# A change to a kernel

A Trainium2 kernel in Tile for eight cores. Each change is traced through the code before it is run; then its result is given, and at the end why.

## The inputs

From the reference program:

~~~python
D_MODEL = 1024
BATCH = 1
SEQ = 1024
DEPTH = 1
CHUNK = 64
Q_BLOCK = 128
HEAD_DIM = 64
A_HEADS = 4
A_VDIM = 2 * HEAD_DIM
B_HEADS = 8
B_LEFT_CHUNKS = 8
B_BAND = (B_LEFT_CHUNKS + 1) * CHUNK
B_REL_CLIP = 128
C_HEADS = 8
T5_BUCKETS = 32
T5_MAX_DIST = 2048
N_BRANCH = 3
A_QK_W = A_HEADS * 2 * HEAD_DIM
A_V_W = A_HEADS * A_VDIM
B_W = B_HEADS * HEAD_DIM
C_W = C_HEADS * HEAD_DIM
IN_WIDTH = 2 * A_QK_W + A_V_W + 3 * B_W + 3 * C_W + C_HEADS + N_BRANCH * D_MODEL
D_FF = -(-8 * D_MODEL // (3 * 256)) * 256
RMS_EPS = 1e-6
NEG_INF = -1e30
kernel_name = "hybrid_gated_diff_band_forget_block"
_drawn_inputs = setup_float32
def setup_float32(seed: int = 0) -> dict:
    key = jax.random.key(0)
    ks = jax.random.split(key, 20)
    f32 = jnp.float32
    nrm = lambda k, shape, s: jax.random.normal(k, shape, f32) * s
    return {
        "x": nrm(ks[0], (BATCH, SEQ, D_MODEL), 1.0),
        "norm_mix_g": 1.0 + nrm(ks[1], (DEPTH, D_MODEL), 0.05),
        "w_in": nrm(ks[2], (DEPTH, D_MODEL, IN_WIDTH), D_MODEL ** -0.5),
        "b_forget": jax.random.uniform(ks[3], (DEPTH, C_HEADS), f32, 2.0, 6.0),
        "diff_lambda": nrm(ks[4], (DEPTH, 4, HEAD_DIM), 0.1),
        "diff_subln_g": 1.0 + nrm(ks[5], (DEPTH, A_VDIM), 0.05),
        "t5_table": nrm(ks[6], (T5_BUCKETS, A_HEADS), 0.5),
        "b_rel_table": nrm(ks[7], (DEPTH, B_REL_CLIP + CHUNK, B_HEADS), 0.5),
        "w_br_a": nrm(ks[8], (DEPTH, A_V_W, D_MODEL), A_V_W ** -0.5),
        "w_br_b": nrm(ks[9], (DEPTH, B_W, D_MODEL), B_W ** -0.5),
        "w_br_c": nrm(ks[10], (DEPTH, C_W, D_MODEL), C_W ** -0.5),
        "w_out": nrm(ks[11], (DEPTH, D_MODEL, D_MODEL), D_MODEL ** -0.5),
        "norm_ffn_g": 1.0 + nrm(ks[12], (DEPTH, D_MODEL), 0.05),
        "w_gate_up": nrm(ks[13], (DEPTH, D_MODEL, 2 * D_FF), D_MODEL ** -0.5),
        "w_down": nrm(ks[14], (DEPTH, D_FF, D_MODEL), D_FF ** -0.5),
        "final_norm_g": 1.0 + nrm(ks[15], (D_MODEL,), 0.05),
    }
def setup_float32(seed=0):
    import zlib
    import numpy as np
    out = dict(_drawn_inputs(seed))
    spreads = {}
    factors = {'diff_lambda': 50.801}
    for name, (base, spread) in spreads.items():
        noise = np.random.default_rng([zlib.crc32(name.encode()), seed]).standard_normal(out[name].shape)
        drawn = base * np.exp(spread * noise) if base else spread * noise
        out[name] = __import__('jax').numpy.asarray(drawn.astype(out[name].dtype))
    for name, factor in factors.items():
        out[name] = (out[name] * factor).astype(out[name].dtype)
    return out
def setup_inputs():
    return {k: jnp.asarray(v).astype(jnp.bfloat16) for k, v in setup_float32(0).items()}
~~~

## The kernel

This version passes the check below. Lines that stand in the diff are not repeated here, as marked.

~~~python
import numpy as np
import ml_dtypes
import concourse.bass as bass
import concourse.tile as tile
from concourse import mybir
from concourse.kernels.custom_comms.operand import get_peer_info
from concourse.libnrt import PhysicalAddress, logical_to_physical_core_id
F32 = mybir.dt.float32
BF = mybir.dt.bfloat16
ACT = mybir.ActivationFunctionType
OP = mybir.AluOpType
P = 128
S = 1024
D = 1024
DC = 8
NT = 8
DFF = 2816
BIG = 1e30
EPS = 1e-6
ALL8 = ("core_a", "core_b", "hbm")
GROUPS = [list(range(8))]
RING = 13
def input_shard_spec():
    return {
# ... lines 25 to 31 stand in the diff
    base = arm.logical - rank
    pas = [
        PhysicalAddress.from_phys(
            logical_to_physical_core_id(base + r, arm.node_id_4, trn_type="TRN2"), node_id=arm.node_id_4
        )
        for r in range(8)
    ]
    return rank, [None] + [get_peer_info(pas[r], pas[0]) for r in range(1, 8)]
def t5_onehot():
    nb = 16
    max_exact = 8
    rel = np.arange(1152) - 1023
    n = np.abs(rel)
    nf = np.maximum(n, 1).astype(np.float32)
    large = max_exact + (
        np.log(nf / np.float32(max_exact)) / np.float32(np.log(2048 / max_exact)) * np.float32(nb - max_exact)
    ).astype(np.int32)
    large = np.minimum(large, nb - 1)
    bucket = np.where(rel > 0, nb, 0) + np.where(n < max_exact, n, large)
    oh = np.zeros((32, 1152), np.float32)
    oh[bucket, np.arange(1152)] = 1.0
    return oh.astype(ml_dtypes.bfloat16)
def kernel(tc, ins, outs):
    nc = tc.nc
    out = outs[0]
    pe, dve, act, pool, sp_ = nc.tensor, nc.vector, nc.scalar, nc.gpsimd, nc.sync
    w_in = ins["w_in"][:, :, :].rearrange("o (k p) c -> p (o k) c", p=P)
    pid_sp = nc.sync.partition_id()
    ident_np = np.eye(P, dtype=np.float32)
    cb = np.zeros((P, 3 * P), np.float32)
    cb[:, 0:P] = ident_np
    cb[:, P:2 * P] = ident_np[::-1]
    cb[:, 2 * P:][np.arange(P)[:, None] < np.arange(P)[None, :]] = BIG
    tri_np = np.triu(np.ones((P, P), np.float32)).view(ml_dtypes.bfloat16)
    cb_d = nc.inline_tensor(np.concatenate([cb.astype(ml_dtypes.bfloat16), tri_np], axis=1), name="cb_c")
    oh_d = nc.inline_tensor(t5_onehot(), name="t5oh_c")
    vrow_d = nc.dram_tensor("vrow", [1, 2048], BF)
    from contextlib import ExitStack
    with ExitStack() as es:
        const = es.enter_context(tc.sbuf_pool(name="const", bufs=1))
        ring = es.enter_context(tc.sbuf_pool(name="ring", bufs=RING))
        ps = es.enter_context(tc.psum_pool(name="ps", bufs=1))
        work = es.enter_context(tc.sbuf_pool(name="work", bufs=2))
        fes = es.enter_context(ExitStack())
        front = fes.enter_context(tc.sbuf_pool(name="front", bufs=1))
        ees = es.enter_context(ExitStack())
        early = ees.enter_context(tc.sbuf_pool(name="early", bufs=1, side="right"))
# ... lines 79 to 101 stand in the diff
        kA = front.tile([P, S], BF, name="kA")
        qB = front.tile([P, S], BF, name="qB")
        qC = front.tile([P, S], BF, name="qC")
        dve.memset(qA[64:128, :], 0.0)
# ... lines 106 to 128 stand in the diff
        wtiles = {}
        wdmas = []
        def sync_after(a, b):
            tc.add_manual_dep(a.ins, b.ins.name,
                              mybir.DependencyInfo(mybir.DependencyClass.Sync, mybir.DependencyReason.DATA),
                              reason="order of transfers")
        def wload(key, shape, src, lag=2):
            t = ring.tile([P, 4096], BF, name=f"w_{key}", tag="w")
            v = t[:, 0:shape[0] * shape[1]].rearrange("p (a b) -> p a b", a=shape[0])
            ins_ = nc.sync.dma_start(out=v, in_=src)
            if not wdmas:
                sync_after(ins_, cc.last_trigger)
            if len(wdmas) >= lag:
                sync_after(ins_, wdmas[-lag])
            wdmas.append(ins_)
            wtiles[key] = v
# ... lines 145 to 151 stand in the diff
            return [nc.sync.dma_start(out=dst, in_=w_in[:, :, bass.ds(col, n)], allow_slow_non_contiguous=True)
                    for dst, col, n in items]
        slices((wa[:, :, 0:64], p64, 64), (wa[:, :, 64:128], 512 + p64, 64),
# ... lines 155 to 172 stand in the diff
            for n in ("a", "c", "b"):
                wload(f"br{n}", (4, 1024), ins["w_br_" + n][:, :, :].rearrange("o (k p) c -> p (o k) c", p=P))
            wo_d = ins["w_out"][:, :, :].rearrange("o (k p) c -> p (o k) c", p=P)
            for h in range(2):
                wload(f"out{h}", (8, 512), wo_d[:, :, h * 512:(h + 1) * 512])
            gu_d = ins["w_gate_up"][:, :, :].rearrange("o (k p) c -> p (o k) c", p=P)
            for j in range(6):
                n = 512 if j < 5 else 256
                wload(f"gt{j}", (8, n), gu_d[:, :, j * 512:j * 512 + n])
                wload(f"up{j}", (8, n), gu_d[:, :, DFF + j * 512:DFF + j * 512 + n])
            wd_d = ins["w_down"][:, :, :].rearrange("o (k p) c -> p (o k) c", p=P)
# ... lines 184 to 225 stand in the diff
            if flip[0]:
                if scale is None:
                    act.copy(dst, src)
                else:
                    act.activation(dst, src, ACT.Identity, scale=scale)
            else:
                if scale is None:
                    dve.tensor_copy(dst, src)
                else:
                    dve.tensor_scalar(dst, src, scale, None, OP.mult)
        va = work.tile([P, 1024], BF, name="va", tag="pb", bufs=3)
        vb = work.tile([P, 1024], BF, name="vb", tag="pb", bufs=3)
        vps = psS("vps")
        vps2 = psG("vps2")
        for n0 in (0, 512):
            pe.matmul(vps[0:1, n0:n0 + 512], t5c[:], oh[:, n0:n0 + 512], start=True, stop=True)
        pe.matmul(vps2[0:1, 0:128], t5c[:], oh[:, 1024:1152], start=True, stop=True)
        act.activation(va[0:1, :], vps[0:1, :], ACT.Copy, scale=-1.0)
        act.activation(vb[0:1, 0:128], vps2[0:1, 0:128], ACT.Copy, scale=-1.0)
        vbb = vb[0:1, 128:896]
        with tc.issue_after(hsc.ins):
            dve.tensor_scalar(vbb[:, 0:511], brow[0:1, 0:1].to_broadcast([1, 511]), -1.0, None, OP.mult)
            dve.tensor_scalar(vbb[:, 511:703], brow[0:1, :], -1.0, None, OP.mult)
            dve.tensor_scalar(vbb[:, 703:768], brow[0:1, 191:192].to_broadcast([1, 65]), -1.0, None, OP.mult)
        nc.sync.dma_start(out=vrow_d[:, 0:1024], in_=va[0:1, :])
        nc.sync.dma_start(out=vrow_d[:, 1024:1920], in_=vb[0:1, 0:896])
        TA = const.tile([P, 1024], BF, name="TA")
        TB = const.tile([P, 640], BF, name="TB")
        vflat = vrow_d[:, :]
        H1 = work.tile([P, 1024], BF, name="H1", tag="pt", bufs=3)
        H2 = work.tile([P, 1024], BF, name="H2", tag="pt", bufs=3)
        nc.sync.dma_start(out=H1[:], in_=bass.AP(vflat.tensor, 0, [[1, P], [1, 1024]]))
        nc.sync.dma_start(out=H2[:, 0:640], in_=bass.AP(vflat.tensor, 1152, [[1, P], [1, 640]]))
        load_rest()
        kBC = front.tile([P, S], BF, name="kBC")
        vv = front.tile([P, NT, 256], BF, name="vv")
        gT = const.tile([P, 3, 8, P], BF, name="gT")
        def gate(b, h):
            pg = psG("pg")
            wt = wtiles[f"g{b}{h}"]
            for c in range(4):
                for k in range(DC):
                    pe.matmul(pg[:, c * P:(c + 1) * P], wt[:, k, c * P:(c + 1) * P], ho[:, k, :],
                              start=(k == 0), stop=(k == DC - 1))
            act.activation(gT[:, b, h * 4:(h + 1) * 4, :], pg[:].rearrange("p (a b) -> p a b", a=4), ACT.Tanh, scale=0.5)
        def sevac(dst, src, scale, eng):
            if eng == 0:
                act.activation(dst, src, ACT.Copy, scale=scale)
# ... lines 274 to 289 stand in the diff
        act.activation(qB[0:64, :], pq[0:64, :], ACT.Copy, scale=-0.125)
# ... lines 291 to 300 stand in the diff
        dve.tensor_copy(TA[:], hps[:])
        hps2 = psS("hps2")
        pe.matmul(hps2[:, 0:512], flipi, H2[:, 0:512], start=True, stop=True)
        pe.matmul(hps2[:, 512:640], flipi, H2[:, 512:640], start=True, stop=True)
        act.copy(TB[:], hps2[:, 0:640])
        pool.memset(TA[0:64, 960:1024], BIG)
        pool.memset(TB[0:64, 576:640], BIG)
        pool.memset(TB[64:128, 0:64], BIG)
# ... lines 309 to 334 stand in the diff
        jobs = [0]
        def attend(br, i):
            lo = max(0, i - 4) if br == "b" else 0
            nb = i + 1 - lo
            w = nb * P
            k0 = lo * P
            q, kk = {"a": (qA, kA), "b": (qB, kBC), "c": (qC, kBC)}[br]
            sp = psS("sp")
            for c in range(0, w, 512):
                n = min(512, w - c)
                last = c + n == w
                pe.matmul(sp[:, c:c + n], q[:, i * P:(i + 1) * P], kk[:, k0 + c:k0 + c + n],
                          start=True, stop=not (last and br == "c"))
                if last and br == "c":
                    pe.matmul(sp[:, w - P:w], ident, cmask, start=False, stop=True)
            if br == "a":
                t = TA[:, 1024 - w:1024]
            elif br == "b":
                t = TB[:, 640 - w:640]
            else:
                t = cbc[:, 0:w]
            sb = work.tile([P, 1024], F32, name="sb", tag="sb", bufs=2)
            mn = work.tile([P, 1], F32, name="mn", tag="mn", bufs=4)
            dve.tensor_tensor_reduce(sb[:, 0:w], t, sp[:, 0:w], 1.0, 3.0e38, OP.add, OP.min, mn[:])
            pb = work.tile([P, 1024], BF, name="pb", tag="pb", bufs=3)
# ... lines 360 to 366 stand in the diff
            pt = work.tile([P, 1024], BF, name="pt", tag="pt", bufs=3)
            dve.tensor_copy(pt[:, 0:w], tp[:, 0:w])
            v0, vn = {"a": (0, 128), "b": (128, 64), "c": (192, 64)}[br]
            po = psO("po")
            for j in range(nb):
                pe.matmul(po[:, 0:vn], pt[:, j * P:(j + 1) * P], vv[:, lo + j, v0:v0 + vn],
                          start=(j == 0), stop=(j == nb - 1))
            dst = {"a": sA, "b": sB, "c": sC}[br]
            act.activation(dst[:, i, :], po[:, 0:vn], ACT.Identity, scale=rl[:])
# ... lines 376 to 388 stand in the diff
        dlv = dl[:].rearrange("p (a b) -> p a b", a=4)
        dve.tensor_tensor(lt[:].rearrange("p (a b) -> p a b", a=2), dlv[:, 0::2, :], dlv[:, 1::2, :], OP.mult)
        dve.reduce_sum(ld[:], lt[:].rearrange("p (a b) -> p a b", a=2), axis=mybir.AxisListType.X)
        act.activation(ld[:], ld[:], ACT.Exp)
# ... lines 393 to 399 stand in the diff
        orr = late.tile([P, 4], F32, name="orr")
# ... lines 401 to 413 stand in the diff
        srcs = {"a": oan[:].rearrange("p a b -> p (a b)"), "b": rB[:].rearrange("p a b -> p (a b)"),
                "c": rC[:].rearrange("p a b -> p (a b)")}
        mT = late.tile([P, 8, P], BF, name="mT")
        acc = late.tile([P, 2, 512], F32, name="acc")
        for step, (bi, n) in enumerate(((0, "a"), (2, "c"), (1, "b"))):
            tp = psG("otp")[:].bitcast(BF)
            for j in range(4):
                pe.transpose(tp[:, j * P:(j + 1) * P], srcs[n][:, j * P:(j + 1) * P], ident)
            o = late.tile([P, 4, P], BF, name=f"oT{n}")
# ... lines 423 to 429 stand in the diff
                        pe.matmul(pb_[:, c * P:(c + 1) * P], wt[:, k, cc_ * P:(cc_ + 1) * P], o[:, k, :],
                                  start=(k == 0), stop=(k == 3))
                gsl = gT[:, bi, h * 4:(h + 1) * 4, :].rearrange("p a b -> p (a b)")
                if step == 0:
                    dve.scalar_tensor_tensor(acc[:, h, :], gsl, 1.0, pb_[:], OP.add, OP.mult)
                else:
                    t = work.tile([P, 512], F32, name="mt", tag="th", bufs=2)[:]
                    dve.scalar_tensor_tensor(t, gsl, 1.0, pb_[:], OP.add, OP.mult)
                    dst = acc[:, h, :] if step == 1 else mT[:, h * 4:(h + 1) * 4, :].rearrange("p a b -> p (a b)")
                    dve.tensor_tensor(dst, acc[:, h, :], t, OP.add)
        fes.close()
        last = es.enter_context(tc.sbuf_pool(name="last", bufs=1, reuse_waits="tile"))
        x1 = late.tile([P, D], F32, name="x1")
        x1b = work.tile([P, D], BF, name="x1b", tag="pb", bufs=3)
        x1j = work.tile([P, D], BF, name="x1j", tag="pb", bufs=3)
# ... lines 445 to 450 stand in the diff
                for k in range(4 * kk_, 4 * kk_ + 4):
                    pe.matmul(pout[:, h * 512:(h + 1) * 512], mT[:, k, :], wtiles[f"out{h}"][:, k, :], start=(k == 0), stop=(k == DC - 1))
        for h in range(2):
            sl = slice(h * 512, (h + 1) * 512)
            dve.scalar_tensor_tensor(x1b[:, sl], pout[:, sl], 0.5, xo[:, sl], OP.mult, OP.add)
            tp = (psT("tpf") if h == 0 else psO("tqf")[:].bitcast(BF))
            for k in range(4):
                pe.transpose(tp[:, k * P:(k + 1) * P], x1b[:, h * 512 + k * P:h * 512 + (k + 1) * P], ident)
            if h == 0:
                dve.tensor_tensor(h2T[:, 0:4, :], tp[:, 0:512].rearrange("p (a b) -> p a b", a=4),
                                  gcol[:, 8:12].unsqueeze(2).to_broadcast([P, 4, P]), OP.mult)
            else:
                for k in range(4):
                    act.activation(h2T[:, 4 + k, :], tp[:, k * P:(k + 1) * P], ACT.Identity, scale=gcol[:, 12 + k:13 + k])
        for h in range(2):
# ... lines 466 to 475 stand in the diff
        aT = late.tile([P, 22, P], BF, name="aT")
# ... lines 477 to 487 stand in the diff
                    for c in range(nch):
                        for k in range(*ks):
                            pe.matmul(dst[:, c * P:(c + 1) * P], wt[:, k, c * P:(c + 1) * P], h2T[:, k, :],
                                      start=(k == 0), stop=(k == DC - 1))
            if j == 0:
                pe.matmul(rps[:, 0:P], onesf[:], rdg[:], start=True, stop=True)
                act.copy(rb[:], rps[:, 0:P])
            gu = work.tile([P, 1024], F32, name="gu", tag="sb", bufs=2)
            th = work.tile([P, 512], F32, name="th", tag="th", bufs=2)
            g3 = gu[:, 0:w].rearrange("p (a b) -> p a b", b=P)
            u3 = gu[:, 512:512 + w].rearrange("p (a b) -> p a b", b=P)
            rbx = rbb.to_broadcast([P, nch, P])
            dve.tensor_tensor(g3, pg[:, 0:w].rearrange("p (a b) -> p a b", b=P), rbx, OP.mult)
            act.activation(th[:, 0:w], gu[:, 0:w], ACT.Tanh, scale=0.5)
            dve.tensor_tensor(u3, pu[:, 0:w].rearrange("p (a b) -> p a b", b=P), rbx, OP.mult)
# ... lines 503 to 535 stand in the diff
~~~

## The check

Each version is built for the chip and then run in the instruction-level simulator with its race detector on. The run must end, and the outputs must be finite and agree with the reference within bounds. A version can fail by a data race, a semaphore race, a deadlock, NaN or inf, wrong values, a read of memory that it has not written, or a refusal by the build. The simulator fills memory that was never written with NaN and refuses most reads of bytes that still belong to an earlier tile. Tile gives a tile its slot at its first write; tiles of one tag take their slots in the order in which the code first writes them, while other ready work may be reordered; a deadlock over slots is found when the kernel is built. The race detector takes semaphore waits and drains, with what follows from them, as order. Queue order serves between TensorE's matmuls and transposes, except in the row-tile case below; on another engine it does not order a compute instruction's write after an earlier compute instruction's read, whatever the distance. It also counts as data races, when nothing orders them, two engines on one PSUM bank and 32-partition quadrant, reads included; two matmuls from different row tiles of one tiling mode into one bank and quadrant; and two Pool instructions in which different Q7 cores both read or both write the same 16 partitions, the cores being counted from each operand's start partition. A wait on an engine's compute instruction covers its earlier compute instructions. Most reads of SBUF or PSUM bytes last written under another tensor's name are refused, padding included.

## Change 1, to the kernel above

~~~diff
--- before.py
+++ after.py
@@ -25,7 +25,6 @@
         "x": (None, ALL8, None),
         "t5_table": (None, ("core_a", "core_b")),
         "b_rel_table": (None, None, ALL8),
-        "b_forget": (None, ALL8),
     }
 def root_peers(arm):
     rank = arm.logical % 8
@@ -79,23 +78,27 @@
         def psS(name):
             return ps.tile([P, 1024], F32, name=name, tag="S", bufs=2)
         def psT(name):
-            return ps.tile([P, 1024], BF, name=name, tag="T", bufs=1)
+            return ps.tile([P, 1024], BF, name=name, tag="T", bufs=2)
         def psG(name):
-            return ps.tile([P, 512], F32, name=name, tag="G", bufs=2)
+            return ps.tile([P, 512], F32, name=name, tag="G", bufs=1)
         def psO(name):
             return ps.tile([P, 512], F32, name=name, tag="O", bufs=1)
         cbt = const.tile([P, 5 * P], BF, name="cbt")
         tri = cbt[:, 3 * P:5 * P].bitcast(F32)
         ident, flipi, cmask = cbt[:, 0:P], cbt[:, P:2 * P], cbt[:, 2 * P:3 * P]
         xo = const.tile([P, D], BF, name="xo")
-        graw = const.tile([16, P], BF, name="graw")
+        graw = const.tile([8, P], BF, name="graw")
+        grawf = const.tile([8, P], BF, name="grawf")
+        wf8 = const.tile([P, DC, 8], BF, name="wf8")
         oh = work.tile([P, 1024], F32, name="oh", tag="sb", bufs=2)[:].bitcast(BF)[0:32, 0:1152]
         t5c = const.tile([32, 1], BF, name="t5c")
         brow = const.tile([1, 192], BF, name="brow")
         gfin = const.tile([P, D], BF, name="gfin")
-        bfg = const.tile([P, 1], BF, name="bfg")
+        bfg = const.tile([P, 8], BF, name="bfg")
         nhalf = const.tile([P, 8], F32, name="nhalf")
         pool.memset(nhalf[:], -0.5)
+        mone = const.tile([P, 1], F32, name="mone")
+        pool.memset(mone[:], -1.0)
         onesf = const.tile([P, P], F32, name="onesf")
         pool.memset(onesf[:], 1.0)
         qA = front.tile([P, S], BF, name="qA")
@@ -106,23 +109,25 @@
         dve.memset(kA[64:128, :], 0.0)
         dve.memset(qB[64:128, :], 0.0)
         dve.memset(qC[0:64, :], 0.0)
-        hTt = early.tile([P, 2, 8, 4, P], BF, name="hT")
+        hTt = early.tile([P, 4, 8, 2, P], BF, name="hT")
+        lfr = const.tile([P, 8, 1], F32, name="lfr")
         rA = const.tile([P, 8, 128], BF, name="rA")
         rB = const.tile([P, 8, 64], BF, name="rB")
         rC = const.tile([P, 8, 64], BF, name="rC")
         ces = es.enter_context(ExitStack())
-        cc = ces.enter_context(tc.collective(replica_groups=GROUPS, shared_outs=[hTt[:], rA[:], rB[:], rC[:]], sems=5))
+        cc = ces.enter_context(tc.collective(replica_groups=GROUPS, shared_outs=[hTt[:], lfr[:], rA[:], rB[:], rC[:]], sems=8))
         def exchange(k, dst, src, **kw):
             inc = cc.remote_dma_broadcast_einops(dst, src, remote_sem=cc.sems[k], **kw)
             cc.wait_inc(cc.sems[k], inc, acquire=[dst])
         def a2a(k, dst, src):
             exchange(k, dst[:], src[:], rearrange="R P S F -> S P R F")
         warm = const.tile([P, 8], F32, name="warm")
-        act.activation(warm[:], nhalf[:], ACT.Exp)
+        act.activation(warm[:], onesf[:, 0:8], ACT.Ln)
         nc.sync.dma_start(out=xo[:], in_=ins["x"][:, :, :].rearrange("o t d -> (o t) d"))
-        act.dma_start(out=graw[0:8, :], in_=ins["norm_mix_g"][:, :].rearrange("o (k p) -> (o k) p", p=P))
+        act.dma_start(out=graw[:], in_=ins["norm_mix_g"][:, :].rearrange("o (k p) -> (o k) p", p=P))
         act.dma_start(out=cbt[:], in_=cb_d[:, :])
-        act.dma_start(out=graw[8:16, :], in_=ins["norm_ffn_g"][:, :].rearrange("o (k p) -> (o k) p", p=P))
+        act.dma_start(out=bfg[:], in_=ins["b_forget"][:, :].partition_broadcast(P).rearrange("p o h -> p (o h)"))
+        act.dma_start(out=wf8[:], in_=w_in[:, :, 4608:4616], allow_slow_non_contiguous=True)
         pool.dma_start(out=t5c[:], in_=ins["t5_table"][:, :])
         pool.dma_start(out=oh, in_=oh_d[:, :])
         pool.dma_start(out=brow[:], in_=ins["b_rel_table"][:, :, :].rearrange("o n h -> o (n h)"))
@@ -145,7 +150,7 @@
         wq = early.tile([P, DC, 128], BF, name="wq")
         wk = early.tile([P, DC, 128], BF, name="wk")
         wa = early.tile([P, DC, 128], BF, name="wa")
-        wv = early.tile([P, DC, 257], BF, name="wv")
+        wv = early.tile([P, DC, 256], BF, name="wv")
         p64 = pid_sp * 64
         vsrc = (pid_sp // 2) * 128
         def slices(*items):
@@ -155,18 +160,17 @@
                (wq[:, :, 0:64], 1536 + p64, 64), (wq[:, :, 64:128], 3072 + p64, 64),
                (wk[:, :, 0:64], 2048 + p64, 64), (wk[:, :, 64:128], 3584 + p64, 64))
         vdmas = slices((wv[:, :, 0:128], 1024 + vsrc, 128), (wv[:, :, 128:192], 2560 + p64, 64),
-                       (wv[:, :, 192:256], 4096 + p64, 64), (wv[:, :, 256:257], 4608 + pid_sp, 1))
+                       (wv[:, :, 192:256], 4096 + p64, 64))
         after_ho = [vdmas[0]]
         dl = const.tile([P, 256], BF, name="dl")
         sg = const.tile([P, 128], BF, name="sg")
         def load_rest():
-            nc.sync.dma_start(out=bfg[:], in_=ins["b_forget"][:, :].partition_broadcast(P).rearrange("p o h -> p (o h)"))
-            wd_first = None
             for b in range(3):
                 for h in range(2):
                     c0 = 4616 + b * 1024 + h * 512
                     wload(f"g{b}{h}", (8, 512), w_in[:, :, c0:c0 + 512])
-                if b == 0:
+                if b == 1:
+                    nc.sync.dma_start(out=grawf[:], in_=ins["norm_ffn_g"][:, :].rearrange("o (k p) -> (o k) p", p=P))
                     nc.sync.dma_start(out=dl[:], in_=ins["diff_lambda"][:, :, :].rearrange("o a b -> o (a b)").partition_broadcast(P).rearrange("p o h -> p (o h)"))
                     nc.sync.dma_start(out=gfin[:], in_=ins["final_norm_g"][:].unsqueeze(0).partition_broadcast(P).rearrange("p o h -> p (o h)"))
                     nc.sync.dma_start(out=sg[:], in_=ins["diff_subln_g"][:, :].partition_broadcast(P).rearrange("p o h -> p (o h)"))
@@ -184,42 +188,55 @@
             for j in range(6):
                 n = 4 if j < 5 else 2
                 wload(f"dn{j}", (n, 1024), wd_d[:, j * 4:j * 4 + n, :])
-        def rsqrt_small(dst, src, n, inv):
-            tmp = work.tile([P, 8], F32, name="rstmp", tag="rstmp")
-            dve.tensor_scalar(tmp[:, 0:n], src, inv, EPS, OP.mult, OP.add)
-            pool.tensor_tensor(dst, tmp[:, 0:n], nhalf[:, 0:n], OP.pow)
         s2x = work.tile([P, 2], F32, name="s2x", tag="s2")
         rx = work.tile([P, 1], F32, name="rx", tag="r2")
-        tmx = work.tile([P, 1], F32, name="tmx", tag="tmx")
         junk = work.tile([P, D], BF, name="jkx", tag="pb", bufs=3)
         act.activation(junk[:, 0:512], xo[:, 0:512], ACT.Square, accum_out=s2x[:, 0:1])
         dve.tensor_tensor_reduce(junk[:, 512:], xo[:, 512:], xo[:, 512:], 1.0, 0.0, OP.mult, OP.add, s2x[:, 1:2])
-        dve.tensor_tensor(s2x[:, 0:1], s2x[:, 0:1], s2x[:, 1:2], OP.add)
-        mv = dve.tensor_scalar(tmx[:], s2x[:, 0:1], 1.0 / D, EPS, OP.mult, OP.add)
-        pool.tensor_tensor(rx[:], tmx[:], nhalf[:, 0:1], OP.pow)
+        dve.tensor_scalar(s2x[:, 0:1], s2x[:, 0:1], s2x[:, 1:2], D * EPS, OP.add, OP.add)
+        pool.tensor_tensor(rx[:], s2x[:, 0:1], nhalf[:, 0:1], OP.pow)
         gcol = const.tile([P, 16], F32, name="gcol")
         gbf = psO("gps")[:].bitcast(BF)
-        pe.transpose(gbf[:, 0:16], graw[:, :], ident[0:16, 0:16])
-        with tc.issue_after(mv.ins):
-            dve.tensor_copy(gcol[:], gbf[:, 0:16])
+        pe.transpose(gbf[:, 0:8], graw[:, :], ident[0:8, 0:8])
         hx = work.tile([P, D], BF, name="hx", tag="pt", bufs=3)
-        dve.tensor_scalar(hx[:, 0:512], xo[:, 0:512], rx[:], None, OP.mult)
-        hsc = dve.tensor_scalar(hx[:, 512:], xo[:, 512:], rx[:], None, OP.mult)
+        dve.tensor_scalar(hx[:, 0:512], xo[:, 0:512], rx[:], 32.0, OP.mult, OP.mult)
+        hsc = dve.tensor_scalar(hx[:, 512:], xo[:, 512:], rx[:], 32.0, OP.mult, OP.mult)
+        with tc.issue_after(hsc.ins):
+            dve.tensor_copy(gcol[:, 0:8], gbf[:, 0:8])
         ho = const.tile([P, DC, P], BF, name="ho")
         tp = psT("tpx")
-        tq = psG("tqx")[:].bitcast(BF)
+        tq = psT("tqx")
         for k in range(8):
             pe.transpose((tp if k < 4 else tq)[:, (k % 4) * P:(k % 4 + 1) * P], hx[:, k * P:(k + 1) * P], ident)
-        dve.tensor_tensor(ho[:, 0:4, :], tp[:, 0:512].rearrange("p (a b) -> p a b", a=4),
-                          gcol[:, 0:4].unsqueeze(2).to_broadcast([P, 4, P]), OP.mult)
+        for k0 in (0, 2):
+            dve.tensor_tensor(ho[:, k0:k0 + 2, :], tp[:, k0 * P:(k0 + 2) * P].rearrange("p (a b) -> p a b", a=2),
+                              gcol[:, k0:k0 + 2].unsqueeze(2).to_broadcast([P, 2, P]), OP.mult)
         for k in range(4, 8):
             evh = act.activation(ho[:, k, :], tq[:, (k - 4) * P:(k - 3) * P], ACT.Identity, scale=gcol[:, k:k + 1])
         sync_after(after_ho[0], evh)
-        for q in range(2):
+        for q in range(4):
             exchange(q, hTt[:, q].rearrange("p r k t -> p r (k t)"),
-                     ho[:, 4 * q:4 * q + 4, :].rearrange("p k t -> p (k t)"), repeat="R p f -> S p R f")
+                     ho[:, 2 * q:2 * q + 2, :].rearrange("p k t -> p (k t)"), repeat="R p f -> S p R f")
+        fps = psO("fps")
+        for k in range(DC):
+            pe.matmul(fps[:, 0:8], ho[:, k, :], wf8[:, k, :], start=(k == 0), stop=(k == DC - 1))
+        bff = const.tile([P, 8], F32, name="bff")
+        fcol = const.tile([P, 8], F32, name="fcol")
+        fab = const.tile([P, 8], F32, name="fab")
+        lfs = const.tile([P, 8, 1], F32, name="lfs")
+        lfsf = lfs[:].rearrange("p a b -> p (a b)")
+        with tc.issue_after(evh.ins):
+            with tc.issue_after(hsc.ins):
+                dve.tensor_copy(bff[:], bfg[:])
+                dve.tensor_tensor(fcol[:], fps[:, 0:8], bff[:], OP.add)
+                dve.scalar_tensor_tensor(fab[:], fcol[:], -1.0, fcol[:], OP.mult, OP.max)
+                act.activation(fab[:], fab[:], ACT.Exp, scale=-1.0)
+                act.activation(fab[:], fab[:], ACT.Ln, bias=1.0)
+                dve.scalar_tensor_tensor(lfsf, fcol[:], 0.0, fab[:], OP.min, OP.subtract)
+        a2a(4, lfr, lfs)
+        lfv = lfr[:].rearrange("p a b -> p (a b)")
         def hTk(k, r0, rn):
-            return hTt[:, k // 4, r0:r0 + rn, k % 4, :]
+            return hTt[:, k // 2, r0:r0 + rn, k % 2, :]
         flip = [0]
         def evac(dst, src, scale=None):
             flip[0] ^= 1
@@ -274,16 +291,16 @@
             else:
                 dve.tensor_scalar(dst, src, scale, None, OP.mult)
         wps = psG("wps")
-        for _ in range(8):
+        for _ in range(5):
             pe.matmul(wps[:], ho[:, 0, :], ho[:, 0:4, :], start=True, stop=True)
         pa = psS("pa")
         pq = psS("pq")
-        pk = [psG("pk0"), psG("pk1")]
+        pk = [psG("pk0"), psO("pk1")]
         HS = [slice(0, 512), slice(512, 1024)]
-        for q in range(2):
+        for q in range(4):
             for wt_, dst in ((wa, lambda hh: pa[:, HS[hh]]), (wq, lambda hh: pq[:, HS[hh]]), (wk, lambda hh: pk[hh][:])):
                 for hh in range(2):
-                    for k in range(4 * q, 4 * q + 4):
+                    for k in range(2 * q, 2 * q + 2):
                         pe.matmul(dst(hh), wt_[:, k, :], hTk(k, 4 * hh, 4), start=(k == 0), stop=(k == DC - 1))
         dve.tensor_copy(kA[0:64, :], pa[64:128, :])
         act.activation(qA[0:64, :], pa[0:64, :], ACT.Copy, scale=-0.125)
@@ -291,10 +308,16 @@
         dve.tensor_scalar(qC[64:128, :], pq[64:128, :], -0.125, None, OP.mult)
         act.copy(kBC[:, 0:512], pk[0][:])
         dve.tensor_copy(kBC[:, 512:1024], pk[1][:])
-        bff = const.tile([P, 1], F32, name="bff")
-        with tc.issue_after(hsc.ins):
-            dve.tensor_copy(bff[:], bfg[:])
-        fcol = const.tile([P, 8], F32, name="fcol")
+        lex = const.tile([P, 8], F32, name="lex")
+        dve.tensor_tensor_scan(lex[:], onesf[:, 0:8], lfv, 0.0, OP.mult, OP.add)
+        dve.tensor_tensor(lex[:], lex[:], lfv, OP.subtract)
+        cbc = front.tile([P, S], F32, name="cbc")
+        cps = psS("cps")
+        for i in range(NT):
+            lr = work.tile([P, P], F32, name="lr", tag="lr")
+            dve.tensor_scalar(lr[:], tri, lfv[:, i:i + 1], lex[:, i:i + 1], OP.mult, OP.add)
+            pe.matmul(cps[:, i * P:(i + 1) * P], onesf[:], lr[:], start=True, stop=True)
+        act.copy(cbc[:], cps[:])
         hps = psS("hps")
         for n0 in (0, 512):
             pe.matmul(hps[:, n0:n0 + 512], flipi, H1[:, n0:n0 + 512], start=True, stop=True)
@@ -309,26 +332,8 @@
         def vproj(i):
             pv = psG("pv")
             for k in range(DC):
-                pe.matmul(pv[:, 0:257], hTk(k, i, 1).rearrange("p a b -> p (a b)"), wv[:, k, :], start=(k == 0), stop=(k == DC - 1))
-            dve.tensor_scalar(fcol[:, i:i + 1], pv[:, 256:257], bff[:], None, OP.add)
+                pe.matmul(pv[:, 0:256], hTk(k, i, 1).rearrange("p a b -> p (a b)"), wv[:, k, :], start=(k == 0), stop=(k == DC - 1))
             evac(vv[:, i, :], pv[:, 0:256])
-        cbc = front.tile([P, S], F32, name="cbc")
-        fab = const.tile([P, 8], F32, name="fab")
-        lf = const.tile([P, 8], F32, name="lf")
-        lex = const.tile([P, 8], F32, name="lex")
-        def make_cbc():
-            dve.scalar_tensor_tensor(fab[:], fcol[:], -1.0, fcol[:], OP.mult, OP.max)
-            act.activation(fab[:], fab[:], ACT.Exp, scale=-1.0)
-            act.activation(fab[:], fab[:], ACT.Ln, bias=1.0)
-            dve.scalar_tensor_tensor(lf[:], fcol[:], 0.0, fab[:], OP.min, OP.subtract)
-            dve.tensor_tensor_scan(lex[:], onesf[:, 0:8], lf[:], 0.0, OP.mult, OP.add)
-            dve.tensor_tensor(lex[:], lex[:], lf[:], OP.subtract)
-            cps = psS("cps")
-            for i in range(NT):
-                lr = work.tile([P, P], F32, name="lr", tag="lr")
-                dve.tensor_scalar(lr[:], tri, lf[:, i:i + 1], lex[:, i:i + 1], OP.mult, OP.add)
-                pe.matmul(cps[:, i * P:(i + 1) * P], onesf[:], lr[:], start=True, stop=True)
-            act.copy(cbc[:], cps[:])
         sA = const.tile([P, NT, 128], BF, name="sA")
         sB = const.tile([P, NT, 64], BF, name="sB")
         sC = const.tile([P, NT, 64], BF, name="sC")
@@ -360,7 +365,7 @@
             ls = work.tile([P, 1], F32, name="ls", tag="ls", bufs=4)
             act.activation(pb[:, 0:w], sb[:, 0:w], ACT.Exp, bias=mn[:], scale=-1.0, accum_out=ls[:])
             rl = work.tile([P, 1], F32, name="rl", tag="rl", bufs=4)
-            dve.reciprocal(rl[:], ls[:])
+            pool.tensor_tensor(rl[:], ls[:], mone[:], OP.pow)
             tp = psT("ptp")
             for j in range(nb):
                 pe.transpose(tp[:, j * P:(j + 1) * P], pb[:, j * P:(j + 1) * P], ident)
@@ -376,13 +381,12 @@
         for i in range(8):
             vproj(i)
             attend("a", i)
-        make_cbc()
         ees.close()
         late = es.enter_context(tc.sbuf_pool(name="late", bufs=1, side="right", reuse_waits="tile"))
-        a2a(2, rA, sA)
+        a2a(5, rA, sA)
         for i in range(8):
             attend("c", i)
-        a2a(3, rC, sC)
+        a2a(6, rC, sC)
         lt = late.tile([P, 128], F32, name="lt")
         ld = late.tile([P, 2], F32, name="ld")
         lam = late.tile([P, 1], F32, name="lam")
@@ -393,7 +397,7 @@
         dve.tensor_tensor(lam[:], ld[:, 1:2], ld[:, 0:1], OP.subtract)
         dve.tensor_scalar(lam[:], lam[:], -0.2, None, OP.add)
         sgs = late.tile([P, 128], F32, name="sgs")
-        dve.tensor_scalar(sgs[:], sg[:], 0.8, None, OP.mult)
+        dve.tensor_scalar(sgs[:], sg[:], 0.8 * 128 ** 0.5, None, OP.mult)
         oa = late.tile([P, 4, 128], F32, name="oa")
         dve.scalar_tensor_tensor(oa[:], rA[:, 1::2, :], lam[:], rA[:, 0::2, :], OP.mult, OP.add)
         oss = late.tile([P, 4], F32, name="oss")
@@ -401,13 +405,14 @@
         oj = work.tile([P, D], BF, name="oj", tag="pb", bufs=3)[:, 0:512].rearrange("p (a b) -> p a b", a=4)
         for h in range(4):
             dve.tensor_tensor_reduce(oj[:, h, :], oa[:, h, :], oa[:, h, :], 1.0, 0.0, OP.mult, OP.add, oss[:, h:h + 1])
-        rsqrt_small(orr[:], oss[:], 4, 1.0 / 128)
+        dve.tensor_scalar(oss[:], oss[:], 128 * EPS, None, OP.add)
+        pool.tensor_tensor(orr[:], oss[:], nhalf[:, 0:4], OP.pow)
         oan = late.tile([P, 4, 128], BF, name="oan")
         for h in range(4):
             dve.scalar_tensor_tensor(oan[:, h, :], oa[:, h, :], orr[:, h:h + 1], sgs[:], OP.mult, OP.mult)
         for i in range(7, -1, -1):
             attend("b", i)
-        a2a(4, rB, sB)
+        a2a(7, rB, sB)
         for b, h in ((0, 0), (0, 1), (1, 0), (1, 1), (2, 0), (2, 1)):
             gate(b, h)
         ces.close()
@@ -423,7 +428,7 @@
             dve.tensor_copy(o[:].rearrange("p a b -> p (a b)"), tp[:, 0:512])
             wt = wtiles[f"br{n}"]
             for h in range(2):
-                pb_ = psG("pbr")
+                pb_ = psG("pbr") if h == 0 or step == 0 else psT("pbr")[:].bitcast(F32)
                 for c in range(4):
                     cc_ = h * 4 + c
                     for k in range(4):
@@ -445,6 +450,9 @@
         s2 = late.tile([P, 2], F32, name="s2")
         r2 = late.tile([P, 1], F32, name="r2")
         h2T = late.tile([P, DC, P], BF, name="h2T")
+        gbf = psO("gps2")[:].bitcast(BF)
+        pe.transpose(gbf[:, 0:8], grawf[:, :], ident[0:8, 0:8])
+        dve.tensor_copy(gcol[:, 8:16], gbf[:, 0:8])
         pout = psS("pout")
         for kk_ in range(2):
             for h in range(2):
@@ -466,10 +474,10 @@
             sl = slice(h * 512, (h + 1) * 512)
             dve.scalar_tensor_tensor(x1[:, sl], pout[:, sl], 0.5, xo[:, sl], OP.mult, OP.add)
             act.activation(x1j[:, sl], x1[:, sl], ACT.Square, accum_out=s2[:, h:h + 1])
-        dve.tensor_tensor(s2[:, 0:1], s2[:, 0:1], s2[:, 1:2], OP.add)
-        rsqrt_small(r2[:], s2[:, 0:1], 1, 1.0 / D)
+        dve.tensor_scalar(s2[:, 0:1], s2[:, 0:1], s2[:, 1:2], D * EPS, OP.add, OP.add)
+        pool.tensor_tensor(r2[:], s2[:, 0:1], nhalf[:, 0:1], OP.pow)
         rdg = work.tile([P, P], F32, name="rdg", tag="lr")
-        dve.tensor_scalar(rdg[:], ident, r2[:], None, OP.mult)
+        dve.tensor_scalar(rdg[:], ident, r2[:], 32.0, OP.mult, OP.mult)
         rps = psO("rps")
         rb = late.tile([P, P], F32, name="rb")
         rbb = rb[:].unsqueeze(1)
@@ -477,11 +485,8 @@
         for j in range(6):
             nch = 4 if j < 5 else 2
             w = nch * P
-            if j % 2 == 0:
-                pp = psS("fgu")
-                pg, pu = pp[:, 0:512], pp[:, 512:1024]
-            else:
-                pg, pu = psG("fg"), psG("fu")
+            pp = psS("fgu")
+            pg, pu = pp[:, 0:512], pp[:, 512:1024]
             for ks in ((0, 8),):
                 for dst, nm in ((pg, "gt"), (pu, "up")):
                     wt = wtiles[f"{nm}{j}"]
@@ -503,33 +508,67 @@
             dve.scalar_tensor_tensor(th[:, 0:w], th[:, 0:w], 1.0, gu[:, 0:w], OP.add, OP.mult)
             dve.tensor_tensor(aT[:, j * 4:j * 4 + nch, :].rearrange("p a b -> p (a b)"), th[:, 0:w], gu[:, 512:512 + w], OP.mult)
         x2 = work.tile([P, D], F32, name="x2", tag="sb", bufs=2)
-        s3 = late.tile([P, 2], F32, name="s3")
+        x2g = work.tile([P, 256], F32, name="x2g", tag="lr2", bufs=1)
+        s3 = late.tile([P, 3], F32, name="s3")
         r3 = late.tile([P, 1], F32, name="r3")
         junk = work.tile([P, D], BF, name="junk", tag="pb", bufs=3)
-        yo = last.tile([P, D], BF, name="yo")
-        for h in range(2):
-            pd = psG("pdn")
-            for k in range(22):
-                pe.matmul(pd[:], aT[:, k, :], wtiles[f"dn{k // 4}"][:, k % 4, h * 512:(h + 1) * 512], start=(k == 0), stop=(k == 21))
-            sl = slice(h * 512, (h + 1) * 512)
-            dve.scalar_tensor_tensor(x2[:, sl], pd[:], 0.5, x1[:, sl], OP.mult, OP.add)
-            act.activation(junk[:, sl], x2[:, sl], ACT.Square, accum_out=s3[:, h:h + 1])
-        dve.tensor_tensor(s3[:, 0:1], s3[:, 0:1], s3[:, 1:2], OP.add)
-        rsqrt_small(r3[:], s3[:, 0:1], 1, 1.0 / D)
-        dve.scalar_tensor_tensor(yo[:], x2[:], r3[:], gfin[:], OP.mult, OP.mult)
-        ya = last.tile([P, 8, D], BF, name="ya")
+        y01 = work.tile([P, D], BF, name="y01", tag="pt", bufs=3)
+        z = work.tile([P, 256], BF, name="z", tag="z", bufs=1)
+        r32 = late.tile([P, 1], F32, name="r32")
+        ra = late.tile([P, 8], F32, name="ra")
+        ya = last.tile([P, 8, 768], BF, name="ya")
+        za = last.tile([P, 8, 256], BF, name="za")
         pool.memset(ya[:], 0.0)
-        with tc.collective(replica_groups=GROUPS, shared_outs=[ya[:]], sems=1) as fc:
+        pool.memset(za[:], 0.0)
+        pool.memset(ra[:], 0.0)
+        od = out[:, :, :].rearrange("o (r p) d -> p (o r) d", p=P)
+        chunks = ((0, 512), (512, 768), (768, 1024))
+        pds = (psG("pd0"), psO("pd1"), psT("pd2")[:].bitcast(F32))
+        with tc.collective(replica_groups=GROUPS, shared_outs=[ya[:], za[:], ra[:]], sems=2) as fc:
+            for ci, (c0, c1) in enumerate(chunks):
+                pd = pds[ci]
+                for k in range(22):
+                    pe.matmul(pd[:, 0:c1 - c0], aT[:, k, :], wtiles[f"dn{k // 4}"][:, k % 4, c0:c1], start=(k == 0), stop=(k == 21))
+                dve.scalar_tensor_tensor(x2[:, c0:c1], pd[:, 0:c1 - c0], 0.5, x1[:, c0:c1], OP.mult, OP.add)
+                act.activation(junk[:, c0:c1], x2[:, c0:c1], ACT.Square, accum_out=s3[:, ci:ci + 1])
+                if ci < 2:
+                    dve.tensor_tensor(y01[:, c0:c1], x2[:, c0:c1], gfin[:, c0:c1], OP.mult)
+                if ci == 1:
+                    dve.tensor_scalar(s3[:, 0:1], s3[:, 0:1], s3[:, 1:2], D * EPS, OP.add, OP.add)
+                    for arm in tc.SwitchCoreId([mybir.EngineType.Pool], n=256):
+                        rank, peers = root_peers(arm)
+                        if rank:
+                            p_ = peers[rank]
+                            for a0, a1 in chunks[:2]:
+                                fc.remote_dma(ya[:, rank, a0:a1], y01[:, a0:a1], remote_sem=fc.sems[0], pid=p_.peer_pid,
+                                              routing_id=p_.peer_routing_id, dma_engine_mask=p_.peer_dma_mask)
+                        else:
+                            fc.wait_entry_barrier(synchronizes=[ya[:]])
+                            fc.wait_inc(fc.sems[0], 2 * sum(p.peer_dma_mask.bit_count() for p in peers[1:]), acquire=[ya[:]])
+            dve.tensor_tensor(s3[:, 0:1], s3[:, 0:1], s3[:, 2:3], OP.add)
+            pool.tensor_tensor(r3[:], s3[:, 0:1], nhalf[:, 0:1], OP.pow)
+            dve.tensor_tensor(x2g[:], x2[:, 768:1024], gfin[:, 768:1024], OP.mult)
+            dve.tensor_scalar(r32[:], r3[:], 32.0, None, OP.mult)
+            dve.tensor_scalar(z[:], x2g[:], r3[:], 32.0, OP.mult, OP.mult)
             for arm in tc.SwitchCoreId([mybir.EngineType.Pool], n=256):
                 rank, peers = root_peers(arm)
                 if rank:
                     p_ = peers[rank]
-                    fc.remote_dma(ya[:, rank, :], yo[:], remote_sem=fc.sems[0], pid=p_.peer_pid,
-                                  routing_id=p_.peer_routing_id, dma_engine_mask=p_.peer_dma_mask)
+                    for dst_, src_ in ((ra[:, rank:rank + 1], r32[:]), (za[:, rank, :], z[:])):
+                        fc.remote_dma(dst_, src_, remote_sem=fc.sems[1], pid=p_.peer_pid,
+                                      routing_id=p_.peer_routing_id, dma_engine_mask=p_.peer_dma_mask)
                 else:
-                    fc.wait_entry_barrier(synchronizes=[ya[:]])
-                    fc.wait_inc(fc.sems[0], sum(p.peer_dma_mask.bit_count() for p in peers[1:]), acquire=[ya[:]])
-        od = out[:, :, :].rearrange("o (r p) d -> p (o r) d", p=P)
-        act.dma_start(out=od[:, 0, :], in_=yo[:])
-        nc.sync.dma_start(out=od[:, 1:4, :], in_=ya[:, 1:4, :])
-        act.dma_start(out=od[:, 4:8, :], in_=ya[:, 4:8, :])
+                    fc.wait_entry_barrier(synchronizes=[za[:], ra[:]])
+                    fc.wait_inc(fc.sems[1], 2 * sum(p.peer_dma_mask.bit_count() for p in peers[1:]), acquire=[za[:], ra[:]])
+        act.dma_start(out=od[:, 0, 768:1024], in_=z[:])
+        dve.tensor_scalar(y01[:, 0:768], y01[:, 0:768], r32[:], None, OP.mult)
+        act.dma_start(out=od[:, 0, 0:768], in_=y01[:, 0:768])
+        nc.sync.dma_start(out=od[:, 1:8, 768:1024], in_=za[:, 1:8, :])
+        for r in range(1, 8):
+            rr_ = ra[:, r:r + 1]
+            if r in (3, 7):
+                act.activation(ya[:, r, :], ya[:, r, :], ACT.Identity, scale=rr_)
+            else:
+                dve.tensor_scalar(ya[:, r, :], ya[:, r, :], rr_, None, OP.mult)
+        nc.sync.dma_start(out=od[:, 1:4, 0:768], in_=ya[:, 1:4, :])
+        act.dma_start(out=od[:, 4:8, 0:768], in_=ya[:, 4:8, :])
~~~

### Trace

1. The diff in order.
 - `b_forget` leaves the shard spec.
 - PSUM tags: T 1→2, G 2→1. `graw` is cut to 8 rows; new `grawf`, `wf8`, `bfg` [P,8], `mone`.
 - `hTt` becomes [P,4,8,2,P]; new `lfr`; `cc` has `sems=8`.
 - Warm-up uses Ln; loads move to the ACT queue; `wv` has 256 columns.
 - `load_rest` loads `grawf` at b == 1. `rsqrt_small` is removed and the norm constants are folded.
 - Exchange runs in four pieces. Forget gates come from `fps` (O), then `a2a(4, lfr, lfs)`.
 - `pk1` moves to O, the `cbc` build moves early, and `rl` moves to Pool.
 - Second `pbr` half goes to T; `gps2` to O; every `fgu` goes to S.
 - The output is three chunks, two send phases on `fc.sems[0..1]`, then scaling on the root.

2. PSUM space: S is 2 × 4 KiB = 4 banks, T is 2 × 2 KiB = 2, G is 1, O is 1. The sum is 8, the whole of PSUM and no more. `bitcast(F32)` of a [P,1024] BF tile gives 512 fp32, one bank, so each matmul output stays in one bank.

3. Can one G or O slot lock the order? G is first written by `vps2`, `wps`, `pk0`, each `pv`, `pg`, `otp`, `pbr`, `pd0`. `vps2` is freed by its ACT copy, which needs nothing later; `wps` has no reader; `pk0` is freed by the copy to `kBC`. O runs `gps`, `fps`, `pk1`, each `po`, `gps2`, `tqf`, `rps`, `pd1`. `gps` is freed by the `gcol` copy behind `hsc`, `fps` by the `fcol` add. No owner waits for its successor. T at the tail is `pbr`, `pbr`, `tpf`, `pd2`, each evacuated before the slot comes round. S alternates `vps`, `pa`, `pq`, `cps`, `hps`, `hps2`, then each `sp`, all evacuated by printed lines. At the end `pout` holds one S slot and `fgu` 0 the other; `fgu` 1 needs `pout` freed, whose last readers, the `x1` lines, come before. The `rps` matmul stands behind `fgu` 0 and needs only `x1` sums. No cycle.

4. Sliced exchange. For q = 0, 1, 3 the source is `ho[:, 0:2]`, `ho[:, 2:4]`, `ho[:, 6:8]`, 256 elements. The destination `hTt[:, q]` is r by (2·128). `hTk(5, 4, 4)` reads `hTt[:, 2, 4:8, 1, :]`, chunk 2·2+1 = 5. The projection loop covers k = 0,1 then 2,3 to 6,7, with start only at k = 0 in each bank. Semaphores 0 to 3 serve once each, 4 for the gates, 5, 6, 7 for A, C, B: eight, as declared, with no reuse.

5. Is the new gate exchange the same quantity? 4608 = 2·512 + 512 + 3·512 + 3·512, so `wf8` holds all eight forget columns. `fps[token, head]` sums `ho[:, k, :]` against `wf8[:, k, :]`. `bfg` is now the full row of 8 on every partition, matching the unsharded input. `lfs[:, h]` goes to rank h, and `lfr[:, r]` holds rank r's 128 tokens, as `sA` tile index goes to rank in `a2a(5, ...)`. `lfv[:, i]` is therefore tile i of this core's head, which the old `lf[:, i]` was. The scan, the subtraction and the `tri` matmul keep their form. The read of `lfr` follows `acquire=[dst]`.

6. Could the earlier `cps` stall the chip? PE waits for `lr`, which waits for `lfr`, which waits for every core's `lfs`. Each `lfs` needs only local `ho`, `wf8`, `bfg`. PE issues `fps` well before `cps` on every core. No core needs a peer's later work, so this closes.

7. Norm constants. (sum + D·EPS)^-0.5 times 32 is (sum/1024 + EPS)^-0.5, for `hx`, `rdg`, `r32`, `z`. For A, (sum + 128·EPS)^-0.5 pairs with 0.8·128^0.5 in `sgs`. For `s3`, columns 0 and 1 and D·EPS join at ci == 1, column 2 later, once. Correct.

8. New operands. `pool.tensor_tensor(rl[:], ls[:], mone[:], OP.pow)` has SBUF operands only; the Trainium skill bars GpSimd from PSUM, and none is there. All start at partition 0, so each Q7 core keeps to its own partitions. VectorE ops with two tensors take at most one from PSUM: `fps` with `bff`, `pd` with `x1`. PSUM writes are matmul fp32 or 8- and 128-wide transposes, even counts. `gcol[:, 8:16]` is written from `gps2` before the `h2T` reads; `grawf` is loaded in `load_rest`.

9. `tpx` and `tqx` share tag T but hold two slots, so DVE on `tp` and ACT on `tq` are in different banks. `pg` and `pu` of `fgu` are the two banks of one S tile. No bank meeting follows; Tile serialises any same-bank pair.

10. Output semaphores. Each peer sends two pieces on `sems[0]`, columns 0:512 and 512:768, and two on `sems[1]`, `r32` and `z`. The root waits for 2·sum of the mask counts on each. One total per semaphore, so no partial count is mistaken for arrival. `ya`, `za` and `ra` are zeroed before the collective opens, and all three are in `shared_outs`. The root calls `wait_entry_barrier` twice, for `ya`, then for `za` and `ra`; whether a second call is accepted is not printed. Peers need nothing from the root's Pool after its entry, so the root's wait in the first switch blocks only its own `r3`.

11. Suspicion: `dve.tensor_scalar(y01[:, 0:768], y01[:, 0:768], r32[:], ...)` overwrites `y01`, which peers' first sends read; does something order them? The old `yo` was never rewritten, so this WAR is new. The write comes after the `with` ends and names the same tile as the send's source; Tile tracks WAR through access history and generates all semaphores, remote sends being tracked too. By that tracking it is ordered, though the send's completion code is unprinted. `z` and `r32` are not rewritten.

12. Root scaling: `ya[:, r, :]` for r = 1..7 times `ra[:, r:r+1]`, after both acquires; column 0 of `ra` is unused. Row 0 is written from `y01` and `z`. Output columns 0:768 and 768:1024 cover all eight rows. On peers `ya`, `za` and `ra` are zeros, so finite. BF rounding before the scale adds one bf16 rounding, small.

13. SBUF: `last` falls from 18 to 16 KiB; `work` gains about 1.5 KiB and `const` a few hundred bytes; growth is small.

14. Weighing: no certain fault was found. The riskiest new access is the in-place scaling of `y01` after it was sent, closed by Tile's WAR tracking of the send's source; next is the second entry-barrier wait. The forecast is a pass, with a data race the likeliest alternative.

Verdict before the run: it passes the check (chance of passing: 66 in 100).

### Result

The version passed the check.

## Why change 1 passed

A near version produced NaN or inf:

~~~text
concourse.bass_interp.WorkerFailure: Worker process crashed during simulation: 1 (exit code 1), 2 (exit code 1), 3 (exit code 1), 4 (exit code 1), 5 (exit code 1), 6 (exit code 1), 8 (exit code 1)
Worker 1 raised bass_rust.NonfiniteError: lfs_222 has 1 nan elements, 0.390625%
(The other workers' errors are in this exception's `raised`, and on stderr.)
~~~

From that version to this one (the hunks that bear on the fault; 2 others are left out):

~~~diff
--- before.py
+++ after.py
@@ -111,5 +111,5 @@
         dve.memset(qC[0:64, :], 0.0)
         hTt = early.tile([P, 4, 8, 2, P], BF, name="hT")
-        lfr = const.tile([P, 8, 2], BF, name="lfr")
+        lfr = const.tile([P, 8, 1], F32, name="lfr")
         rA = const.tile([P, 8, 128], BF, name="rA")
         rB = const.tile([P, 8, 64], BF, name="rB")
@@ -224,6 +224,6 @@
         fcol = const.tile([P, 8], F32, name="fcol")
         fab = const.tile([P, 8], F32, name="fab")
-        lfs = const.tile([P, 8, 2], BF, name="lfs")
-        lfsf = lfs[:].rearrange("p a b -> p (a b)").bitcast(F32)
+        lfs = const.tile([P, 8, 1], F32, name="lfs")
+        lfsf = lfs[:].rearrange("p a b -> p (a b)")
         with tc.issue_after(evh.ins):
             with tc.issue_after(hsc.ins):
@@ -235,5 +235,5 @@
                 dve.scalar_tensor_tensor(lfsf, fcol[:], 0.0, fab[:], OP.min, OP.subtract)
         a2a(4, lfr, lfs)
-        lfv = lfr[:].rearrange("p a b -> p (a b)").bitcast(F32)
+        lfv = lfr[:].rearrange("p a b -> p (a b)")
         def hTk(k, r0, rn):
             return hTt[:, k // 2, r0:r0 + rn, k % 2, :]
~~~

The easiest place to break was the forget-gate exchange `a2a(4, lfr, lfs)`, a push of fp32 values. It holds because both ends are now `[P, 8, 1], F32`: the gate line writes fp32 into `lfs`, the exchange moves fp32, and `lfv` reads fp32.

The near version declared `lfs` and `lfr` as `[P, 8, 2], BF` and bitcast them to F32 only for the gate line's write and in `lfv`, so the exchange itself read bf16. The message reports `lfs_222 has 1 nan elements, 0.390625%`. One in 256 fits one receiver's slice, 128 partitions × 2 bf16 halves. Likely the low half of a finite fp32 value had all-ones exponent bits, which read as a bf16 NaN. The gate line gives finite values: `OP.min` with 0 minus Ln(1 + exp(-|f|)).

The deciding rule comes from the message: the simulator tests the elements that a push such as this `rearrange` broadcast reads in the dtype of the view it reads them through, here `src[:]` of `lfs` with no bitcast, so bf16. The DMA page makes a cast of differing source and destination dtypes, and always of a float32r destination. Both ends were BF, so on a chip the halves would likely have been copied unchanged and rejoined (not run).

The trace in hindsight. The forecast was right, but the trace never checked the dtype of `lfr` and `lfs`; step 5 followed only their values and indices.

Step 1, "second `pbr` half goes to T": only for `step` 1 and 2; at step 0 both halves stay in G (`h == 0 or step == 0`).

Step 9, "Tile serialises any same-bank pair": that holds for two different engines; two TensorE accesses to one bank of one tile get queue order only.

Step 10, "the root's wait in the first switch blocks only its own `r3`": `fc.wait_inc` only declares the count; it holds no engine, and later users of `ya` wait.

Steps 10 and 11 left two doubts on unprinted lines: the second `wait_entry_barrier` and the `y01` rewrite after its send. The pass shows the checker accepts both, and settles neither for a chip.

To carry over. When fp32 values are sent between cores through a tile, check that the view the transfer takes is fp32 at both ends, by the tile's dtype or by a bitcast, since this simulator reported a NaN in fp32 bits read through a bf16 view.
